# A change to a kernel

A Trainium2 kernel in raw Bass. Each change is traced through the code before it is run; then its result is given, and at the end why.

## The inputs

From the reference program:

~~~python
D_MODEL = 1024
BATCH = 1
SEQ = 1024
DEPTH = 2
N_A = DEPTH // 2
N_B = DEPTH - N_A
E_A = D_MODEL
CONV_WIDTH = 3
CONV_GROUPS = 16
N_HEADS = 8
QK_NOPE = 64
QK_ROPE = 32
V_HEAD = 64
KV_RANK = 256
Q_RANK = 384
E_B = N_HEADS * V_HEAD
ROPE_THETA = 10000.0
Q_BLOCK = 128
SOFTMAX_SCALE = 1.0 / math.sqrt(QK_NOPE + QK_ROPE)
EPS = 1e-6
kernel_name = "yoco_shortconv_mla_hybrid"
_drawn_inputs = setup_inputs
def setup_inputs(seed: int = 0) -> dict:
    key = jax.random.key(seed)
    ks = jax.random.split(key, 16)
    f32 = jnp.float32
    def w(k, shape, fan_in):
        return jax.random.normal(k, shape, f32) * (fan_in ** -0.5)
    def gain(k, shape):
        return 1.0 + 0.1 * jax.random.normal(k, shape, f32)
    x = jax.random.normal(ks[0], (BATCH, SEQ, D_MODEL), f32)
    positions = jnp.broadcast_to(jnp.arange(SEQ, dtype=jnp.int32), (BATCH, SEQ))
    return {
        "x": x,
        "positions": positions,
        "a_norm": gain(ks[1], (N_A, D_MODEL)),
        "a_w_in": w(ks[2], (N_A, D_MODEL, 4 * E_A), D_MODEL),
        "a_conv": w(ks[3], (N_A, CONV_WIDTH, E_A), CONV_WIDTH),
        "a_w_out": w(ks[4], (N_A, E_A, D_MODEL), E_A),
        "kv_norm": gain(ks[5], (D_MODEL,)),
        "w_dkv": w(ks[6], (D_MODEL, KV_RANK + QK_ROPE), D_MODEL),
        "ckv_norm": gain(ks[7], (KV_RANK,)),
        "w_ukv": w(ks[8], (KV_RANK, N_HEADS * (QK_NOPE + V_HEAD)), KV_RANK),
        "b_norm": gain(ks[9], (N_B, D_MODEL)),
        "b_w_in": w(ks[10], (N_B, D_MODEL, Q_RANK + E_B), D_MODEL),
        "b_q_norm": gain(ks[11], (N_B, Q_RANK)),
        "b_w_uq": w(ks[12], (N_B, Q_RANK, N_HEADS * (QK_NOPE + QK_ROPE)), Q_RANK),
        "b_w_out": w(ks[13], (N_B, E_B, D_MODEL), E_B),
        "final_norm": gain(ks[14], (D_MODEL,)),
    }
def setup_inputs(seed=0):
    import zlib
    import numpy as np
    out = dict(_drawn_inputs(seed))
    spreads = {}
    factors = {'kv_norm': 6.12, 'ckv_norm': 6.095, 'b_norm': 6.09, 'b_q_norm': 8.0}
    for name, (base, spread) in spreads.items():
        noise = np.random.default_rng([zlib.crc32(name.encode()), seed]).standard_normal(out[name].shape)
        drawn = base * np.exp(spread * noise) if base else spread * noise
        out[name] = __import__('jax').numpy.asarray(drawn.astype(out[name].dtype))
    for name, factor in factors.items():
        out[name] = (out[name] * factor).astype(out[name].dtype)
    return out
~~~

## The kernel

This version passes the check below. Parts that the changes do not touch are left out, as marked.

~~~python
from contextlib import ExitStack
import numpy as np
import concourse.bass as bass
from concourse import mybir
F32 = mybir.dt.float32
F32R = mybir.dt.float32r
BF16 = mybir.dt.bfloat16
I32 = mybir.dt.int32
ALU = mybir.AluOpType
ACT = mybir.ActivationFunctionType
AX_X = mybir.AxisListType.X
P = 128
S = 1024
D = 1024
KC = D // P
TB = S // P
HALF = 512
CONV_WIDTH = 3
HEADS = 8
PAIRS = HEADS // 2
NOPE, ROPE, VH = 64, 32, 64
RH = ROPE // 2
KV_RANK, Q_RANK = 256, 384
CKV, CQ = KV_RANK // P, Q_RANK // P
GC = HEADS * VH // P
SCALE = 1.0 / float(np.sqrt(np.float64(NOPE + ROPE)))
EPS = 1e-6
# ... lines 28 to 58 left out
def trunk(nc, x, positions, a_norm, a_w_in, a_conv, a_w_out, kv_norm, w_dkv, ckv_norm, w_ukv,
          b_norm, b_w_in, b_q_norm, b_w_uq, b_w_out, final_norm, const, out):
    x_d = x.rearrange("a (t p) d -> p (a t) d", p=P)
    out_d = out.rearrange("a (t p) d -> p (a t) d", p=P)
# ... lines 63 to 68 left out
    w_bo_d = b_w_out.rearrange("a (k p) n -> p (a k) n", p=P)
    x2_d = nc.dram_tensor("x2_scratch", [S, D], F32, kind="Internal").ap()
    x2_d = x2_d.rearrange("(t p) d -> p t d", p=P)
    with ExitStack() as ctx:
        def sem(name):
            return ctx.enter_context(nc.semaphore(name))
# ... lines 75 to 87 left out
        ssq = const_sb("ssq", [P, 2 * TB])
        msq = const_sb("msq", [P, 2 * TB])
        rms = const_sb("rms", [P, 2 * TB])
# ... lines 91 to 96 left out
        def at(name, kib, shape, dt=F32):
            return nc.alloc_sbuf_tensor_at(name, shape, dt, offset=arena + kib * K)
# ... lines 99 to 148 left out
        rs_wide = at("rs_wide", 88, [P, TB, 2, VH])
        gs = at("gs", 92, [P, S])
        og = at("og", 112, [P, GC, S])
        u_raw = at("u_raw", 64, [P, 10, P])
# ... lines 153 to 166 stand in the diff
        ones = cst[:, C_ONE:C_ONE + 1]
        ps = ctx.enter_context(nc.psum_tensor("ps", [P, 4, 2 * HALF], F32))
        s_ident = sem("identity_in")
        s_ga = sem("a_norm_in")
# ... lines 171 to 221 left out
        s_pjv = sem("proj_evac_dve")
        s_sphi = sem("split_hi")
        s_splo = sem("split_lo")
        s_s = sem("scores_done")
# ... lines 226 to 228 left out
        s_t = sem("p_transposed")
# ... lines 230 to 236 left out
        s_og = sem("og_done")
        s_ogh = sem("og_hi")
        s_ogl = sem("og_lo")
        s_wb = [sem("wb_in0"), sem("wb_in1")]
# ... lines 241 to 247 stand in the diff
        s_fm = sem("final_ms_half")
        s_fms = sem("final_ms")
        s_fr = sem("final_rsqrt")
        s_y = sem("y_normed")
        s_out = [sem("out_written0"), sem("out_written1")]
# ... lines 253 to 255 left out
        b_tiles += [("b", c * P, g_b) for c in range(CQ + GC)]
# ... lines 257 to 265 left out
        def tile_done(n):
            return n + 3
        def slot_free(n):
            return n + 1
# ... lines 270 to 275 stand in the diff
            def load_w_in(j, t, part):
                sp.dma_start(raw[:, t % 2], w_in_d[:, :, bass.ds(j * P + (part * D - P), P)]
                             ).then_inc(s_raw[t % 2], 16)
            def rows(n, source):
                return g_rows[G_OFF[n]:G_OFF[n] + source.shape[0], :], source
            sp.dma_start(cst[:, C_ID:C_ID + P], const[:, C_ID:C_ID + P]).then_inc(s_ident, 16)
            sp.dma_start(*rows(0, a_norm.rearrange("a (k p) -> (a k) p", p=P))).then_inc(s_ga, 16)
            load_w_in(1, 0, 1)
            for t in range(4):
                sp.dma_start(x_in[:, t, :], x_d[:, t, :]).then_inc(s_x[t], 16)
            load_w_in(1, 1, 2)
            for t in range(4, TB):
                sp.dma_start(x_in[:, t, :], x_d[:, t, :]).then_inc(s_x[t], 16)
            others = [rows(1, kv_norm.rearrange("(k p) -> k p", p=P)),
# ... lines 290 to 295 left out
            for dst, src in others:
                sp.dma_start(dst, src).then_inc(s_const, 16)
            for t, part in ((2, 3), (3, 0)):
                sp.wait_ge(s_wlo, slot_free(t))
                load_w_in(1, t, part)
            with sp.Fori(2, KC + 1) as j:
                for t, part in enumerate((1, 2, 3, 0)):
                    sp.wait_ge(s_wlo, slot_free(4 * j + (t - 4)))
                    load_w_in(j, t, part)
            with sp.Fori(1, KC // 2 + 1) as i:
                for t in range(2):
                    sp.wait_ge(s_wlo, slot_free(2 * i + (OUT0 + t - 2)))
                    sp.dma_start(raw[:, t], w_out_d[:, :, bass.ds(i * 2 * P + (t - 2) * P, P)]
                                 ).then_inc(s_raw[t], 16)
            def load_b(e):
                kind, col, _ = b_tiles[e]
                n = B0 + e
                sp.wait_ge(s_wlo, slot_free(n))
                dst = raw[:, n % 2]
                if kind == "rope":
                    cols = [(0, col, ROPE), (ROPE, col + RH, RH), (ROPE + RH, col, RH)]
# ... lines 317 to 319 left out
                else:
                    src = w_dkv_d if kind == "dkv" else w_b_d
                    sp.dma_start(dst, src[:, :, col:col + P]).then_inc(s_raw[n % 2], 16)
            def write_x2(t):
                sp.wait_ge(s_x2s, t + 1)
                sp.dma_start(x2_d[:, t, :], x2_st[t % 2][:]).then_inc(s_x2w[t % 2], 16)
            load_b(0)
            load_b(1)
            sp.wait_ge(s_tile, tile_done(B0 - 1))
            sp.dma_start(pos_i[:], positions[0:1, :].broadcast_to([P, S])).then_inc(s_pos, 16)
# ... lines 330 to 334 left out
            def load_pair(c):
                per = NOPE + ROPE
                for odd, base_col in ((0, 0), (1, P // 2)):
# ... lines 338 to 340 left out
                    for to, frm, m in parts:
                        sp.dma_start(u_raw[:, odd * CQ:(odd + 1) * CQ, to:to + m],
                                     w_uq_d[:, :, bass.ds(c * 2 * per + odd * per + frm, m)]
                                     ).then_inc(s_u, 16)
                for what in range(2):
                    for odd in range(2):
                        sp.dma_start(u_raw[:, 2 * CQ + what * CKV:2 * CQ + (what + 1) * CKV,
                                           odd * NOPE:(odd + 1) * NOPE],
                                     w_ukv_d[:, :, bass.ds(c * 4 * NOPE + (2 * odd + what) * NOPE, NOPE)]
                                     ).then_inc(s_u, 16)
            load_pair(0)
            sp.wait_ge(s_clo, CKV + CQ)
            sp.dma_start(g_f[:], final_norm.rearrange("(a d) -> a d", a=1).broadcast_to([P, D])
                         ).then_inc(s_gf, 16)
# ... lines 355 to 418 stand in the diff
                for half in halves:
                    if half == 1 and mid is not None:
                        mid()
                    cols = slice(half * HALF, (half + 1) * HALF)
                    for k in range(nk):
                        if before is not None and half == halves[0]:
                            before(k)
                        for i, (w, z) in enumerate(((wh, xh), (wh, xl), (wl, xh))):
                            mm = nc.tensor.matmul(dst[:, cols], w(k), z(k, cols),
                                                  start=(k == 0 and i == 0),
                                                  stop=(k == nk - 1 and i == 2))
                return mm
# ... lines 431 to 434 left out
            def widened(dst, wide):
                for t in range(TB):
                    mm = nc.tensor.transpose(dst[:, t * P:(t + 1) * P], wide[:, t, :], ident)
                return mm
            def square_sums(dst, of, first):
                for t in range(TB):
                    mm = nc.tensor.matmul(dst[:, first + t:first + t + 1], of[:, t * P:(t + 1) * P],
# ... lines 442 to 449 left out
            def x_units(first, last):
                for u in range(first, last):
# ... lines 452 to 455 left out
                    for t in range(4):
                        if k == 0:
                            pe.wait_ge(s_x[4 * half + t], 16)
                        mm = nc.tensor.transpose(bank[:, t * P:(t + 1) * P],
                                                 x_in[:, 4 * half + t, k * P:(k + 1) * P], ident)
                    mm.then_inc(s_xtp, 1)
# ... lines 462 to 510 left out
            def stream_back(t):
                if t >= 1:
                    pe.wait_ge(s_x2s, t)
                for k in range(KC):
                    mm = nc.tensor.transpose(ps[:, 3, k * P:(k + 1) * P],
# ... lines 516 to 520 left out
            def rotated_key():
                pe.wait_ge(s_kr, 1)
                pe.wait_ge(s_cn, CKV + CQ)
                for half in range(2):
                    mm = nc.tensor.matmul(ps[:, 3, half * HALF:(half + 1) * HALF],
# ... lines 526 to 548 left out
            def project(name, c, bank):
                dst = ps[:, bank // 2, bank % 2 * HALF:(bank % 2 + 1) * HALF]
                half = int(name[-1])
                cols = slice(half * HALF, (half + 1) * HALF)
                if name[0] == "r":
                    for t in range(4):
                        mm = nc.tensor.transpose(dst[:, t * P:(t + 1) * P],
                                                 rs_wide[:, 4 * half + t].rearrange("p a b -> p (a b)"),
                                                 ident)
                elif name[:2] == "vt":
                    for t in range(4):
                        kb = 4 * half + t
                        mm = nc.tensor.transpose(dst[:, t * P:(t + 1) * P],
                                                 v_t[:, kb * P:(kb + 1) * P], ident)
                else:
                    first, nk = {"qe": (0, CQ), "qo": (CQ, CQ), "k": (2 * CQ, CKV),
                                 "v": (2 * CQ + CKV, CKV)}[name[:-1]]
                    for k in range(nk):
# ... lines 567 to 569 left out
                        for i, (w, z) in enumerate(passes):
                            mm = nc.tensor.matmul(dst, w[:, first + k, :], z,
                                                  start=(k == 0 and i == 0),
                                                  stop=(k == nk - 1 and i == 2))
                mm.then_inc(s_pj, 1)
            def scores(h, g, q):
                width = (g + 1) * 2 * P
                qs = slice((2 * g + q) * P, (2 * g + q + 1) * P)
                for at0 in range(0, width, HALF):
                    w = min(HALF, width - at0)
                    dst = ps[:, q, at0:at0 + w]
                    last = at0 + w == width
                    for i, (a, b) in enumerate(((q_h, k_h), (q_h, k_l), (q_l, k_h))):
                        mm = nc.tensor.matmul(dst, a[h][:, qs], b[h][:, at0:at0 + w],
                                              start=(i == 0), stop=(i == 2 and not last))
                    if last:
                        mm = nc.tensor.matmul(ps[:, q, width - 2 * P:width], identb[:], maskb[:, q, :],
                                              start=False, stop=True)
                mm.then_inc(s_s, 1)
# ... lines 589 to 591 left out
            for i, name in enumerate(PROJ):
                if i >= 4:
                    was = PROJ[i - 4]
                    if was in BY_ACT:
                        pe.wait_ge(s_pja, act_count(None, was))
                    else:
                        pe.wait_ge(s_pjv, dve_count(None, was))
                if name == "qe0":
                    pe.wait_ge(s_clo, CKV + CQ)
                if name == "vt0":
                    pe.wait_ge(s_pja, act_count(None, "v1"))
                project(name, None, PRO_BANKS[i % 4])
            pe.wait_ge(s_ev, evacuated(LAST))
            pe.wait_ge(s_splo, split_done(0, "qe"))
            pe.wait_ge(s_krlo, 2)
            scores(0, 3, 0)
# ... lines 608 to 613 stand in the diff
                    if i == 0:
                        pe.wait_ge(s_exp, 16 * c + (2 * step + 2))
                    pe.wait_ge(s_tl, 20 * c + (n + 1))
                    for j in range(2):
                        for q in range(2):
                            kb = 2 * i + j
                            mm = nc.tensor.transpose(
                                ps[:, 2, (n % 2) * HALF + (2 * j + q) * P:
                                   (n % 2) * HALF + (2 * j + q + 1) * P],
                                prob[q][:, kb * P:(kb + 1) * P], ident)
                    mm.then_inc(s_t, 1)
                def score(step, q):
                    nxt = next_scores(step, last)
                    if nxt is not None:
                        nh, ng, number = nxt
                        if q == 0 and step == 3:
                            pe.wait_ge(s_splo, split_done(c, "qo"))
                        if q == 0 and step == 7:
                            pe.wait_ge(s_splo, 6 + split_done(c, "qe"))
                        pe.wait_ge(s_exp, 16 * c + (number + q - 1))
                        scores(nh, ng, q)
                def times_v(step):
                    h, g = STEPS[step]
                    pe.wait_ge(s_o, 8 * c + (step + 1))
                    pe.wait_ge(s_splo, split_done(c, "vo" if h else "ve"))
                    for kb in range(2 * g + 2):
                        if kb % 2 == 0:
                            pe.wait_ge(s_tl, 20 * c + (2 + t_before(step) + kb // 2 + 1))
                        for part in (pt_h[step % 2], pt_l[step % 2]):
                            mm = nc.tensor.matmul(ps[:, 3, 0:2 * P], vv[h][:, kb, :], part[:, kb, :],
                                                  start=(kb == 0 and part is pt_h[step % 2]),
# ... lines 645 to 654 stand in the diff
                            pe.wait_ge(s_pja, act_count(c, was))
                        else:
                            pe.wait_ge(s_pjv, dve_count(c, was, last))
                    if name == "k0":
                        pe.wait_ge(s_ulo, c + 2)
                    if name == "vt0":
                        pe.wait_ge(s_pja, act_count(c, "v1"))
                    project(name, c, 7)
                for step, (_, g) in enumerate(STEPS):
                    before, after = units_of(step, last)
# ... lines 665 to 676 left out
                    if step == 7:
                        times_v(step)
                    for name in after[1:]:
                        unit(name)
# ... lines 681 to 706 stand in the diff
                return nc.scalar.activation(dst, src, ACT.Copy, **more)
            def weight_hi(n, slot):
                act.wait_ge(s_tile, slot_free(n))
                copy(w_h[:, slot], raw[:, slot]).then_inc(s_whi, 1)
            act.wait_ge(s_gtp, 1)
            copy(gt[:, 0:KC], ps[:, 2, 0:KC]).then_inc(s_gt, 1)
            def x_hi(u):
                half, k = u // KC, u % KC
                bank = ps[:, 2 + u % 4 // 2, u % 2 * HALF:(u % 2 + 1) * HALF]
                act.wait_ge(s_xtp, u + 1)
                copy(act_h[:, k, half * HALF:(half + 1) * HALF], bank).then_inc(s_xhi, 1)
# ... lines 718 to 725 left out
            for t in range(TB):
                nc.scalar.activation(junk[:, t, :], x_in[:, t, :], ACT.Square,
                                     accum_out=ssq[:, t:t + 1]).then_inc(s_xsq, 1)
# ... lines 729 to 731 left out
            copy(gt[:, KC:], ps[:, 2, KC:G_ROWS]).then_inc(s_gt, 1)
            act.wait_ge(s_rt, 1)
            copy(r_bc[:], ps[:, 3]).then_inc(s_rsb, 1)
# ... lines 735 to 740 left out
            with act.Fori(0, KC) as j:
# ... lines 742 to 748 left out
                copy(y_h[:, j, :], cv[:]).then_inc(s_yhi, 1)
            def stream(i, t, last):
# ... lines 751 to 758 left out
                copy(act_h[:, m, :], xt[:, m, :]).then_inc(s_x2hi, 1)
# ... lines 760 to 811 left out
            copy(k_h[0][NOPE:P, :], ps[NOPE:P, 3]).then_inc(s_krhi, 1)
            copy(k_h[1][0:NOPE, :], ps[0:NOPE, 3]).then_inc(s_krhi, 1)
            def proj_evac(name, c):
# ... lines 815 to 819 left out
                act.wait_ge(s_pj, pj_count(c, name))
                if c is not None and name == "k0":
                    act.wait_ge(s_splo, split_done(c, "ko"))
                if c is not None and name == "vt0":
                    act.wait_ge(s_splo, split_done(c, "vo"))
                if name[:2] == "vt":
                    dst = v_f[:, 4 * half:4 * half + 4, :].rearrange("p a b -> p (a b)")
                else:
                    dst = (k_f if name[0] == "k" else v_t)[:, half * HALF:(half + 1) * HALF]
                copy(dst, src).then_inc(s_pja, 1)
            def split_hi(what):
                odd = 1 if what[1] == "o" else 0
                rows = slice(NOPE, P) if odd else slice(0, NOPE)
# ... lines 833 to 839 left out
            for name in PROJ:
                proj_evac(name, None)
                if name == "k1":
                    act.wait_ge(s_pja, act_count(None, "k1"))
                    split_hi("ke")
                if name == "qe1":
                    act.wait_ge(s_pjv, dve_count(None, "qe1"))
# ... lines 847 to 858 left out
            act.wait_ge(s_pja, act_count(None, "vt1"))
            split_hi("ve")
            def attention(c, last):
                def o_low(step):
                    act.wait_ge(s_pv, 8 * c + (step + 1))
# ... lines 864 to 870 stand in the diff
                        n = t_before(step) + i
                        act.wait_ge(s_t, 20 * c + (n + 1))
                        copy(pt_h[step % 2][:, 2 * i:2 * i + 2, :].rearrange("p a b -> p (a b)"),
                             ps[:, 2, n % 2 * HALF:(n % 2 + 1) * HALF]).then_inc(s_th, 1)
                    nxt = next_scores(step, last)
                    def next_exp(q):
                        number = nxt[2]
                        if q == 0:
                            act.wait_ge(s_t, 20 * c + (t_before(step) + g + 1))
# ... lines 880 to 882 left out
                    for i in range(min(2, g + 1)):
                        hi(i)
                    for name in before:
                        proj_evac(name, c)
                    for i in range(2, g + 1):
# ... lines 888 to 890 left out
                        hi(i)
                    if step == 0:
                        if not last:
                            act.wait_ge(s_u, 192 * c + 384)
                            act.wait_ge(s_pj, 12 * c + 10)
                            copy(u_h[:], u_raw[:]).then_inc(s_uhi, 1)
# ... lines 897 to 902 stand in the diff
                    if step == 3 and not last:
                        act.wait_ge(s_s, 16 * c + 8)
                        act.wait_ge(s_pja, act_count(c, "k1"))
                        split_hi("ke")
                    if step == 4 and not last:
                        act.wait_ge(s_pjv, dve_count(c, "qe1"))
                        split_hi("qe")
# ... lines 910 to 937 stand in the diff
            attention(PAIRS - 1, True)
            for t in range(TB):
                for half in range(2):
                    cols = slice(half * HALF, (half + 1) * HALF)
                    n = 2 * t + half
# ... lines 943 to 949 stand in the diff
            def rsqrt(first, n, waited):
                pool.wait_ge(s_ms, waited)
                nc.gpsimd.tensor_tensor(rms[:, first:first + n], msq[:, first:first + n],
                                        cst[:, C_POW:C_POW + 1].broadcast_to([P, n]),
                                        ALU.pow).then_inc(s_pow, 1)
            def weight_gain(n, fill, slot, gain):
                pool.wait_ge(s_raw[slot], fill)
                nc.gpsimd.tensor_tensor(raw[:, slot], raw[:, slot],
                                        gain.unsqueeze(2).broadcast_to([P, KC, P]), ALU.mult
# ... lines 959 to 980 left out
            def split_lo(what, number):
                odd = 1 if what[1] == "o" else 0
                rows = slice(NOPE, P) if odd else slice(0, NOPE)
                pool.wait_ge(s_sphi, number + 1)
                if not isinstance(number, int) or number > 0:
                    pool.wait_ge(s_splo, number)
                if what[0] == "q":
                    dst, src, hi = q_l[odd][:], q_f[odd][:], q_h[odd][:]
                elif what[0] == "k":
                    dst, src, hi = k_l[odd][rows, :], k_f[rows, :], k_h[odd][rows, :]
                else:
                    dst, src = vv[odd][:, :, VH:2 * VH], v_f[:, :, odd * VH:(odd + 1) * VH]
                    hi = vv[odd][:, :, 0:VH]
                nc.gpsimd.tensor_tensor(dst, src, hi.bitcast(F32), ALU.subtract).then_inc(s_splo, 1)
            for number, what in enumerate(("ke", "qe", "ve")):
                split_lo(what, number)
            def widen(c, done):
                pool.wait_ge(s_rr, c + 1)
                pool.wait_ge(s_splo, done)
# ... lines 1000 to 1025 left out
        def _(dve):
            tt, ts, stt = nc.vector.tensor_tensor, nc.vector.tensor_scalar, nc.vector.scalar_tensor_tensor
# ... lines 1028 to 1043 left out
            def x_lo(u):
                half, k = u // KC, u % KC
                cols = slice(half * HALF, (half + 1) * HALF)
# ... lines 1047 to 1138 left out
            rows = slice(0, 2 * ROPE)
# ... lines 1140 to 1154 left out
            def rotary_tables():
# ... lines 1156 to 1160 left out
                tt(zk[:], zk[:], tq[1][rows, :], ALU.mult).then_inc(s_kr, 1)
# ... lines 1162 to 1196 left out
            tt(u_l[:], u_raw[:], u_h[:].bitcast(F32), ALU.subtract).then_inc(s_ulo, 1)
            evacuate(8)
            for k in range(CQ):
# ... lines 1200 to 1203 left out
                tt(cq_l[k][:], zc[:, CKV + k, :], cq_h[:, k, :].bitcast(F32), ALU.subtract
                   ).then_inc(s_clo, 1)
            evacuate(9)
            dve.wait_ge(s_krhi, 2)
            tt(k_l[0][NOPE:P, :], ps[NOPE:P, 3], k_h[0][NOPE:P, :].bitcast(F32), ALU.subtract
               ).then_inc(s_krlo, 1)
# ... lines 1210 to 1215 stand in the diff
                cols = slice(half * HALF, (half + 1) * HALF)
                bank = PRO_BANKS[PROJ.index(name) % 4] if c is None else 7
                src = ps[:, bank // 2, bank % 2 * HALF:(bank % 2 + 1) * HALF]
                dve.wait_ge(s_pj, pj_count_last(name) if last else pj_count(c, name))
                if name[0] == "r":
                    tt(gs[:, cols], src, gate[:, c, cols], ALU.mult).then_inc(s_pjv, 1)
                    return
                odd = 1 if name[1] == "o" else 0
                if c is not None and half == 0:
                    dve.wait_ge(s_splo, split_done(c, "qo" if odd else "qe"))
                tt(q_f[odd][:, cols], src, tq[odd][:, cols], ALU.mult).then_inc(s_pjv, 1)
            for name in PROJ:
                proj_evac(name, None)
            def row_max(number, c, step, q):
                slot = 2 * (step % 2) + q
                g = STEPS[step % 8][1]
                dve.wait_ge(s_s, 16 * c + (number + 1))
# ... lines 1233 to 1235 left out
                ts(smaxn[:, slot:slot + 1], smax[:, slot:slot + 1], -SCALE, None, ALU.mult
# ... lines 1237 to 1239 left out
            def attention(c, last):
                def o_add(step):
                    h, g = STEPS[step]
                    if step == 0:
                        dve.wait_ge(s_og, c + 1)
                    dve.wait_ge(s_om, 8 * c + (step + 1))
                    tt(o_t[h * VH:(h + 1) * VH, g * 2 * P:(g + 1) * 2 * P], ps[0:VH, 3, 0:2 * P],
# ... lines 1247 to 1254 stand in the diff
                    def lo(i):
                        n = t_before(step) + i
                        dve.wait_ge(s_th, 20 * c + (n + 1))
                        dst = pt_l[step % 2][:, 2 * i:2 * i + 2, :].rearrange("p a b -> p (a b)")
                        hi = pt_h[step % 2][:, 2 * i:2 * i + 2, :].rearrange("p a b -> p (a b)")
                        tt(dst, ps[:, 2, n % 2 * HALF:(n % 2 + 1) * HALF], hi.bitcast(F32),
                           ALU.subtract).then_inc(s_tl, 1)
# ... lines 1262 to 1266 left out
                    if nxt is not None:
                        row_max(nxt[2], c, step + 1, 0)
                        row_max(nxt[2] + 1, c, step + 1, 1)
                    for name in before:
                        proj_evac(name, c, last)
                    for i in range(2, g + 1):
                        lo(i)
# ... lines 1274 to 1287 stand in the diff
                        proj_evac(name, c, last)
                if last:
# ... lines 1290 to 1326 stand in the diff
_INS = ["x", "positions", "a_norm", "a_w_in", "a_conv", "a_w_out", "kv_norm", "w_dkv", "ckv_norm",
        "w_ukv", "b_norm", "b_w_in", "b_q_norm", "b_w_uq", "b_w_out", "final_norm"]
def kernel(**inputs):
    import concourse.bacc as bacc
# ... lines 1331 to 1343 left out
~~~

## The check

Each version is built for the chip and then run in the instruction-level simulator with its race detector on. The run must end, and the outputs must be finite and agree with the reference within bounds. A version can fail by a data race, a semaphore race, a deadlock, NaN or inf, wrong values, a read of memory that it has not written, or a refusal by the build. The simulator fills memory that was never written with NaN and refuses most reads of bytes that still belong to an earlier tile.

## Change 1, to the kernel above

~~~diff
--- before.py
+++ after.py
@@ -153,14 +153,15 @@
         u_h = at("u_h", 69, [P, 10, P], F32R)
         u_l = at("u_l", 74, [P, 10, P], F32R)
         o_lo = at("o_lo", 180, [VH, 2 * P])
-        og_h = at("og_h", 0, [P, GC, S], F32R)
-        og_l = at("og_l", 16, [P, GC, S], F32R)
+        og_h = at("og_h", 188, [P, GC - 1, S], F32R)
+        og_l = at("og_l", 160, [P, GC - 1, S], F32R)
+        og_h3 = at("og_h3", 0, [P, S], F32R)
+        og_l3 = at("og_l3", 4, [P, S], F32R)
         wb_raw = [at("wb_raw0", 205, [P, D]), at("wb_raw1", 209, [P, D])]
         wb_h = at("wb_h", 140, [P, GC, D], F32R)
         wb_l = at("wb_l", 64, [P, GC, D], F32R)
         g_f = at("g_f", 128, [P, D])
-        x2_r = [at("x2_r0", 48, [P, D]), at("x2_r1", 52, [P, D])]
-        x3 = [at("x3_0", 40, [P, D]), at("x3_1", 44, [P, D])]
+        x3 = [at(f"x3_{t}", o, [P, D]) for t, o in enumerate((132, 136, 156, 172, 201, 213, 176, 112))]
         x3_sq = at("x3_sq", 56, [P, D])
         y_out = [at("y_out0", 32, [P, D]), at("y_out1", 36, [P, D])]
         ident = cst[:, C_ID:C_ID + P]
@@ -241,7 +242,9 @@
         s_wbh = sem("wb_hi")
         s_wbl = sem("wb_lo")
         s_gf = sem("gf_in")
-        s_x2r = [sem("x2_read0"), sem("x2_read1")]
+        s_x2r = [sem(f"x2_read{t}") for t in range(TB)]
+        s_f = sem("early_product")
+        s_fx = sem("early_added")
         s_fin = sem("last_product")
         s_x3 = sem("x3_done")
         s_x3q = sem("x3_squared")
@@ -270,6 +273,43 @@
         def evacuated(n):
             return n + 5
         CONSTS = 6
+        STEPS = [(h, g) for h in range(2) for g in (3, 0, 2, 1)]
+        UNITS = {1: (["k0"], ["k1"]), 2: (["v0"], ["qe0"]), 3: ([], ["qe1"]), 4: (["v1"], ["qo0"]),
+                 5: ([], ["vt0"]), 6: (["qo1"], ["vt1"]), 7: ([], ["r0", "r1"])}
+        EARLY = 4
+        LAST_UNITS = {3: ([], ["f0"]), 4: (["f1"], ["f2"]), 5: (["f3"], ["f4"]),
+                      6: (["f5"], ["f6"]), 7: (["f7"], ["r0", "r1"])}
+        LAST_ORDER = (4, 5, 0, 6, 1, 7, 2, 3)
+        PROJ = [u for s in range(1, 7) for part in UNITS[s] for u in part]
+        ORDER = PROJ + ["r0", "r1"]
+        BY_ACT = ("k0", "k1", "v0", "v1", "vt0", "vt1")
+        BY_DVE = ("qe0", "qe1", "qo0", "qo1", "r0", "r1")
+        PRO_BANKS = (2, 3, 4, 5)
+        def units_of(step, last):
+            return (LAST_UNITS if last else UNITS).get(step, ([], []))
+        def pj_count(c, name):
+            if c is None:
+                return PROJ.index(name) + 1
+            return 12 * c + (10 + ORDER.index(name) + 1)
+        def pj_count_last(name):
+            return 10 + 12 * (PAIRS - 1) + ("r0", "r1").index(name) + 1
+        def act_count(c, name):
+            return BY_ACT.index(name) + 1 if c is None else 6 * c + (6 + BY_ACT.index(name) + 1)
+        SPLITS = ("ke", "qe", "ve", "ko", "vo", "qo")
+        def dve_count(c, name, last=False):
+            if c is None:
+                return BY_DVE.index(name) + 1
+            if last:
+                return 4 + 6 * (PAIRS - 1) + ("r0", "r1").index(name) + 1
+            return 6 * c + (4 + BY_DVE.index(name) + 1)
+        def next_scores(step, last):
+            if step < 7:
+                return STEPS[step + 1] + (2 * (step + 1),)
+            return None if last else STEPS[0] + (16,)
+        def t_before(step):
+            return sum(g + 1 for _, g in STEPS[:step])
+        def split_done(c, what):
+            return 6 * c + (SPLITS.index(what) + 1)
         block = ctx.enter_context(nc.Block())
         @block.sync
         def _(sp):
@@ -355,64 +395,39 @@
             with sp.Fori(0, PAIRS - 1) as c:
                 sp.wait_ge(s_ulo, c + 1)
                 load_pair(c + 1)
+            def load_wb(k):
+                sp.dma_start(wb_raw[k % 2][:], w_bo_d[:, k, :]).then_inc(s_wb[k % 2], 16)
+            def load_x2(t):
+                sp.dma_start(x3[t][:], x2_d[:, t, :]).then_inc(s_x2r[t], 16)
             sp.wait_ge(s_pj, 10 + 12 * (PAIRS - 1))
-            for k in range(GC):
-                if k >= 2:
-                    sp.wait_ge(s_wbl, k - 1)
-                sp.dma_start(wb_raw[k % 2][:], w_bo_d[:, k, :]).then_inc(s_wb[k % 2], 16)
+            load_wb(0)
+            load_wb(1)
             for w in s_x2w:
                 sp.wait_ge(w, 16 * TB // 2)
-            sp.wait_ge(s_t, 20 * PAIRS)
-            def write_out(t):
-                sp.wait_ge(s_y, t + 1)
-                sp.dma_start(out_d[:, t, :], y_out[t % 2][:]).then_inc(s_out[t % 2], 16)
-            for t in range(TB):
-                if t >= 2:
-                    sp.wait_ge(s_x3, 2 * (t - 1))
-                sp.dma_start(x2_r[t % 2][:], x2_d[:, t, :]).then_inc(s_x2r[t % 2], 16)
-                if t >= 2:
-                    write_out(t - 2)
-            write_out(TB - 2)
+            for t in (4, 5, 2, 3):
+                load_x2(t)
+            sp.wait_ge(s_pjv, 4 + 6 * (PAIRS - 1))
+            load_x2(0)
+            load_x2(1)
+            for k in range(2, GC):
+                sp.wait_ge(s_wbl, k - 1)
+                load_wb(k)
+            sp.wait_ge(s_splo, split_done(PAIRS - 1, "vo"))
+            load_x2(6)
+            sp.wait_ge(s_ogl, 1)
+            load_x2(7)
+            def write_out(i):
+                sp.wait_ge(s_y, i + 1)
+                sp.dma_start(out_d[:, LAST_ORDER[i], :], y_out[i % 2][:]).then_inc(s_out[i % 2], 16)
+            for i in range(TB - 1):
+                write_out(i)
             for half in range(2):
                 cols = slice(half * HALF, (half + 1) * HALF)
                 sp.wait_ge(s_y, TB + half)
-                sp.dma_start(out_d[:, TB - 1, cols], y_out[(TB - 1) % 2][:, cols]
+                sp.dma_start(out_d[:, LAST_ORDER[-1], cols], y_out[(TB - 1) % 2][:, cols]
                              ).then_inc(s_out[(TB - 1) % 2], 16)
             sp.wait_ge(s_out[0], 16 * TB // 2)
             sp.wait_ge(s_out[1], 16 * (TB // 2 + 1))
-        STEPS = [(h, g) for h in range(2) for g in (3, 0, 2, 1)]
-        UNITS = {1: (["k0"], ["k1"]), 2: (["v0"], ["qe0"]), 3: ([], ["qe1"]), 4: (["v1"], ["qo0"]),
-                 5: ([], ["vt0"]), 6: (["qo1"], ["vt1"]), 7: ([], ["r0", "r1"])}
-        PROJ = [u for s in range(1, 7) for part in UNITS[s] for u in part]
-        ORDER = PROJ + ["r0", "r1"]
-        BY_ACT = ("k0", "k1", "v0", "v1", "vt0", "vt1")
-        BY_DVE = ("qe0", "qe1", "qo0", "qo1", "r0", "r1")
-        PRO_BANKS = (2, 3, 4, 5)
-        def units_of(step, last):
-            return UNITS.get(step, ([], [])) if not last or step == 7 else ([], [])
-        def pj_count(c, name):
-            if c is None:
-                return PROJ.index(name) + 1
-            return 12 * c + (10 + ORDER.index(name) + 1)
-        def pj_count_last(name):
-            return 10 + 12 * (PAIRS - 1) + ("r0", "r1").index(name) + 1
-        def act_count(c, name):
-            return BY_ACT.index(name) + 1 if c is None else 6 * c + (6 + BY_ACT.index(name) + 1)
-        SPLITS = ("ke", "qe", "ve", "ko", "vo", "qo")
-        def dve_count(c, name, last=False):
-            if c is None:
-                return BY_DVE.index(name) + 1
-            if last:
-                return 4 + 6 * (PAIRS - 1) + ("r0", "r1").index(name) + 1
-            return 6 * c + (4 + BY_DVE.index(name) + 1)
-        def next_scores(step, last):
-            if step < 7:
-                return STEPS[step + 1] + (2 * (step + 1),)
-            return None if last else STEPS[0] + (16,)
-        def t_before(step):
-            return sum(g + 1 for _, g in STEPS[:step])
-        def split_done(c, what):
-            return 6 * c + (SPLITS.index(what) + 1)
         @block.tensor
         def _(pe):
             def products(dst, wh, wl, xh, xl, nk, before=None, halves=(0, 1), mid=None):
@@ -608,6 +623,16 @@
             pe.wait_ge(s_pja, 6)
             pe.wait_ge(s_pjv, 4)
             scores(0, 3, 1)
+            def last_products(dst, t, half, chunks, starts, stops):
+                rows = slice(t * P, (t + 1) * P)
+                cols = slice(half * HALF, (half + 1) * HALF)
+                for k in chunks:
+                    oh, ol = (og_h3, og_l3) if k == GC - 1 else (og_h[:, k, :], og_l[:, k, :])
+                    for i, (a, b) in enumerate(((oh, wb_h), (oh, wb_l), (ol, wb_h))):
+                        mm = nc.tensor.matmul(dst, a[:, rows], b[:, k, cols],
+                                              start=(starts and k == chunks[0] and i == 0),
+                                              stop=(stops and k == chunks[-1] and i == 2))
+                return mm
             def attention(c, last):
                 def turn(step, i):
                     n = t_before(step) + i
@@ -645,10 +670,23 @@
                                                   stop=(kb == 2 * g + 1 and part is pt_l[step % 2]))
                     mm.then_inc(s_pv, 1)
                 def unit(name):
+                    if name[0] == "f":
+                        n = int(name[1:])
+                        if n == 0:
+                            pe.wait_ge(s_wbl, GC - 1)
+                            pe.wait_ge(s_ogl, GC - 1)
+                            pe.wait_ge(s_pjv, 6 * c + 4)
+                        else:
+                            pe.wait_ge(s_fx, n)
+                        last_products(ps[:, 3, HALF:], n // 2, n % 2, range(GC - 1), True, True
+                                      ).then_inc(s_f, 1)
+                        return
                     if name == "r0":
                         pe.wait_ge(s_rsw, c + 1)
-                    if name == "k0" or (last and name == "r0"):
+                    if name == "k0":
                         pe.wait_ge(s_pjv, 6 * c + 4)
+                    elif last and name == "r0":
+                        pe.wait_ge(s_fx, 2 * EARLY)
                     else:
                         was = ORDER[ORDER.index(name) - 1]
                         if was in BY_ACT:
@@ -681,26 +719,19 @@
             with pe.Fori(0, PAIRS - 1) as c:
                 attention(c, False)
             attention(PAIRS - 1, True)
-            def last_products(t, half, chunks):
-                rows = slice(t * P, (t + 1) * P)
-                cols = slice(half * HALF, (half + 1) * HALF)
-                for k in chunks:
-                    for i, (a, b) in enumerate(((og_h, wb_h), (og_h, wb_l), (og_l, wb_h))):
-                        mm = nc.tensor.matmul(ps[:, t % 2, cols], a[:, k, rows], b[:, k, cols],
-                                              start=(k == 0 and i == 0),
-                                              stop=(k == GC - 1 and i == 2))
-                return mm
             pe.wait_ge(s_wbl, GC)
-            pe.wait_ge(s_ogl, GC - 1)
-            for t in range(2):
+            for i in range(2):
                 for half in range(2):
-                    last_products(t, half, range(GC - 1))
+                    last_products(ps[:, i, half * HALF:(half + 1) * HALF], LAST_ORDER[i], half,
+                                  range(GC - 1), True, False)
             pe.wait_ge(s_ogl, GC)
-            for t in range(TB):
+            for i, t in enumerate(LAST_ORDER):
+                some = i < 2 or t < EARLY
                 for half in range(2):
-                    if t >= 2:
-                        pe.wait_ge(s_x3, 2 * (t - 2) + half + 1)
-                    last_products(t, half, range(GC) if t >= 2 else (GC - 1,)).then_inc(s_fin, 1)
+                    if i >= 2:
+                        pe.wait_ge(s_x3, 2 * (i - 2) + half + 1)
+                    last_products(ps[:, i % 2, half * HALF:(half + 1) * HALF], t, half,
+                                  (GC - 1,) if some else range(GC), i >= 2, True).then_inc(s_fin, 1)
         @block.scalar
         def _(act):
             def copy(dst, src, **more):
@@ -864,7 +895,10 @@
                     copy(o_lo[:], ps[VH:P, 3, 0:2 * P]).then_inc(s_om, 1)
                 def og_hi(k):
                     act.wait_ge(s_og, k + 2)
-                    copy(og_h[:, k, :], og[:, k, :]).then_inc(s_ogh, 1)
+                    copy(og_h3[:] if k == GC - 1 else og_h[:, k, :], og[:, k, :]).then_inc(s_ogh, 1)
+                def wb_hi(k):
+                    act.wait_ge(s_wb[k % 2], 16 * (k // 2 + 1))
+                    copy(wb_h[:, k, :], wb_raw[k % 2][:]).then_inc(s_wbh, 1)
                 for step, (h, g) in enumerate(STEPS):
                     before, after = units_of(step, last)
                     def hi(i):
@@ -897,6 +931,9 @@
                         act.wait_ge(s_pja, 6 * c + 6)
                         split_hi("ko")
                         split_hi("vo")
+                        if last:
+                            og_hi(0)
+                            og_hi(1)
                     if step == 1:
                         act.wait_ge(s_pjv, 6 * c + 4)
                         split_hi("qo")
@@ -910,28 +947,28 @@
                     if step == 7 and not last:
                         act.wait_ge(s_pja, act_count(c, "vt1"))
                         split_hi("ve")
-                    if last and 1 <= step <= GC:
-                        k = step - 1
-                        act.wait_ge(s_wb[k % 2], 16 * (k // 2 + 1))
-                        copy(wb_h[:, k, :], wb_raw[k % 2][:]).then_inc(s_wbh, 1)
+                    if last and step == 1:
+                        wb_hi(0)
+                        wb_hi(1)
+                    if last and step == 3:
+                        wb_hi(2)
+                    if last and step == 5:
+                        wb_hi(3)
                     if nxt is not None and g != 3:
                         next_exp(0)
                         if step == 7:
                             o_low(6)
                         next_exp(1)
-                    if last and step == 7:
-                        act.wait_ge(s_s, 16 * PAIRS)
-                        og_hi(0)
+                    if last and step == 2:
+                        og_hi(2)
                     if 1 <= step < 7 or (last and step == 7):
                         o_low(step - 1)
                     for name in after:
                         proj_evac(name, c)
-                    if last and step == 7:
-                        og_hi(1)
                     if step == 7:
                         o_low(step)
                     if last and step == 7:
-                        og_hi(2)
+                        act.wait_ge(s_s, 16 * PAIRS)
                         og_hi(3)
             with act.Fori(0, PAIRS - 1) as c:
                 attention(c, False)
@@ -943,7 +980,7 @@
                     act.wait_ge(s_x3, n + 1)
                     if n >= 2:
                         act.wait_ge(s_x3q, n - 1)
-                    nc.scalar.activation(x3_sq[:, cols], x3[t % 2][:, cols], ACT.Square,
+                    nc.scalar.activation(x3_sq[:, cols], x3[LAST_ORDER[t]][:, cols], ACT.Square,
                                          accum_out=ssq[:, n:n + 1]).then_inc(s_x3q, 1)
         @block.gpsimd
         def _(pool):
@@ -1210,6 +1247,13 @@
             tt(k_l[1][0:NOPE, :], ps[0:NOPE, 3], k_h[1][0:NOPE, :].bitcast(F32), ALU.subtract
                ).then_inc(s_krlo, 1)
             def proj_evac(name, c, last=False):
+                if name[0] == "f":
+                    n = int(name[1:])
+                    part = x3[n // 2][:, n % 2 * HALF:(n % 2 + 1) * HALF]
+                    dve.wait_ge(s_f, n + 1)
+                    dve.wait_ge(s_x2r[n // 2], 16)
+                    tt(part, part, ps[:, 3, HALF:], ALU.add).then_inc(s_fx, 1)
+                    return
                 if name not in BY_DVE:
                     return
                 half = int(name[-1])
@@ -1247,8 +1291,8 @@
                        o_lo[:], ALU.add).then_inc(s_o, 1)
                 def og_lo(k):
                     dve.wait_ge(s_ogh, k + 1)
-                    tt(og_l[:, k, :], og[:, k, :], og_h[:, k, :].bitcast(F32), ALU.subtract
-                       ).then_inc(s_ogl, 1)
+                    hi, to = (og_h3[:], og_l3[:]) if k == GC - 1 else (og_h[:, k, :], og_l[:, k, :])
+                    tt(to, og[:, k, :], hi.bitcast(F32), ALU.subtract).then_inc(s_ogl, 1)
                 for step, (h, g) in enumerate(STEPS):
                     nxt = next_scores(step, last)
                     before, after = units_of(step, last)
@@ -1274,14 +1318,13 @@
                     if step == 0 and not last:
                         dve.wait_ge(s_uhi, c + 2)
                         tt(u_l[:], u_raw[:], u_h[:].bitcast(F32), ALU.subtract).then_inc(s_ulo, 1)
-                    if last and step == 7:
-                        og_lo(0)
                     if step >= 1:
                         o_add(step - 1)
                     for name in after[:1]:
                         proj_evac(name, c, last)
-                    if last and step == 7:
-                        og_lo(1)
+                    if last and step in (1, 2, 3):
+                        dve.wait_ge(s_splo, split_done(c, "qo"))
+                        og_lo(step - 1)
                     if step == 7:
                         o_add(step)
                     for name in after[1:]:
@@ -1290,37 +1333,35 @@
                     dve.wait_ge(s_pjv, dve_count(c, "r1", last))
                     dve.wait_ge(s_o, 8 * c + 9)
                     tt(og[:, c, :], o_t[:], gs[:], ALU.mult).then_inc(s_og, 1)
-                    og_lo(2)
                     og_lo(3)
             dve.wait_ge(s_gsilu, GC)
             with dve.Fori(0, PAIRS - 1) as c:
                 attention(c, False)
             attention(PAIRS - 1, True)
-            def normed(t, cols):
-                dve.wait_ge(s_fr, t + 1)
-                if t == 0:
+            def normed(i, cols):
+                dve.wait_ge(s_fr, i + 1)
+                if i == 0:
                     dve.wait_ge(s_gf, 16)
-                if t >= 2:
-                    dve.wait_ge(s_out[t % 2], 16 * (t // 2))
-                stt(y_out[t % 2][:, cols], x3[t % 2][:, cols], rms[:, t:t + 1], g_f[:, cols],
+                if i >= 2:
+                    dve.wait_ge(s_out[i % 2], 16 * (i // 2))
+                stt(y_out[i % 2][:, cols], x3[LAST_ORDER[i]][:, cols], rms[:, i:i + 1], g_f[:, cols],
                     ALU.mult, ALU.mult).then_inc(s_y, 1)
-            for t in range(TB):
-                dve.wait_ge(s_x2r[t % 2], 16 * (t // 2 + 1))
-                if t >= 2:
-                    dve.wait_ge(s_y, t - 1)
+            dve.wait_ge(s_fx, 2 * EARLY)
+            for i, t in enumerate(LAST_ORDER):
+                dve.wait_ge(s_x2r[t], 16)
                 for half in range(2):
                     cols = slice(half * HALF, (half + 1) * HALF)
-                    dve.wait_ge(s_fin, 2 * t + half + 1)
-                    tt(x3[t % 2][:, cols], x2_r[t % 2][:, cols], ps[:, t % 2, cols], ALU.add
+                    dve.wait_ge(s_fin, 2 * i + half + 1)
+                    tt(x3[t][:, cols], x3[t][:, cols], ps[:, i % 2, cols], ALU.add
                        ).then_inc(s_x3, 1)
-                    if t >= 1 and half == 0:
-                        normed(t - 1, slice(0, D))
-                dve.wait_ge(s_x3q, 2 * t + 1)
-                ts(msq[:, 0:1], ssq[:, 2 * t:2 * t + 1], 1.0 / D, EPS, ALU.mult, ALU.add
+                    if i >= 1 and half == 0:
+                        normed(i - 1, slice(0, D))
+                dve.wait_ge(s_x3q, 2 * i + 1)
+                ts(msq[:, 0:1], ssq[:, 2 * i:2 * i + 1], 1.0 / D, EPS, ALU.mult, ALU.add
                    ).then_inc(s_fm, 1)
-                dve.wait_ge(s_x3q, 2 * t + 2)
-                dve.wait_ge(s_fm, t + 1)
-                stt(msq[:, 1:2], ssq[:, 2 * t + 1:2 * t + 2], 1.0 / D, msq[:, 0:1], ALU.mult, ALU.add
+                dve.wait_ge(s_x3q, 2 * i + 2)
+                dve.wait_ge(s_fm, i + 1)
+                stt(msq[:, 1:2], ssq[:, 2 * i + 1:2 * i + 2], 1.0 / D, msq[:, 0:1], ALU.mult, ALU.add
                     ).then_inc(s_fms, 1)
             normed(TB - 1, slice(0, HALF))
             normed(TB - 1, slice(HALF, D))
~~~

### Trace

1. The diff, hunk by hunk.
- Buffers: `og_h` and `og_l` shrink to three chunks at KiB 188 and 160. `og_h3` and `og_l3` hold chunk 3 at 0 and 4. `x2_r` goes, and `x3` becomes eight tiles of 4 KiB.
- Semaphores: `s_x2r` grows to eight; `s_f` and `s_fx` are new.
- The tables (`STEPS` to `split_done`) move above the block. `LAST_UNITS` brings units f0 to f7; `EARLY = 4` and `LAST_ORDER` are new.
- Sync queue: `load_wb` and `load_x2` are placed early, and outputs follow `LAST_ORDER`.
- Tensor: `last_products` takes `dst`; f units write `ps[:, 3, HALF:]` and increment `s_f`; the tail is reordered.
- Scalar: `og_hi` moves to steps 0, 2 and 7; `wb_hi` moves to steps 1, 3 and 5.
- Vector: `proj_evac` gets an f branch; `og_lo(0..2)` move to steps 1 to 3; the tail uses `x3[t]` in place.

2. Buffer spans. `og_h` is 3 * 1024 * 4 bytes, so 188–200. `og_l` is 160–172. The x3 tiles lie at 132–136, 136–140, 156–160, 172–176, 201–205, 213–217, 176–180 and 112–116. `wb_raw` is 205–213, `wb_h` 140–156, `wb_l` 64–80, `g_f` 128–132, `o_lo` 180–181. The only overlap of a new range with another of the printed buffers is `x3[7]` with `og[:, 0, :]` (112–116). `load_x2(7)` follows `sp.wait_ge(s_ogl, 1)`. That increment comes from `og_lo(0)`, which reads `og[:, 0]` after `og_hi(0)` has read it, so the overlap is ordered. The earlier owners of 132–140, 156–180, 188–205 and 213–217 are in lines left out, as are the base of the arena and its end.

3. Does `og_h3` at 0 overwrite something live? The old code wrote 0–32 after `act.wait_ge(s_s, 16 * PAIRS)`. The new code keeps that wait before `og_hi(3)`. `og_l3` is written by `og_lo(3)`, which waits `s_ogh` at 4, behind that copy. Both lie inside a range that the old version reused under the same condition.

4. Are the early `og_hi` calls satisfiable? `og_hi(k)` waits `s_og` at k + 2. `o_add(0)` of pair c waits `s_og` at c + 1, so one increment precedes pair 0 and each pair adds one. After pair 2, `s_og` is 4. Thus `og_hi(0)`, `(1)` and `(2)` need 2, 3 and 4, all present in pair 3. `og_hi(3)` needs 5, which pair 3's final multiply gives at the end of step 7; the scalar queue reaches it after everything else in step 7. No circle there.

5. The weight path. `wb_hi(0)` and `wb_hi(1)` run at step 1 on loads gated by `s_pj` at 46. `wb_hi(2)` at step 3 needs `s_wb[0]` at 32, so `load_wb(2)`, so `s_wbl` at 1. Where GpSimd issues its four low parts is left out. The old scalar order also blocked at step 3 on `s_wbl` at 1 and at step 4 on 2, so the first two low parts precede anything that needs step 7. The third, now needed at f0, cannot be placed from the printed lines.

6. Bank of the f units. `ps[:, 3, HALF:]` is the bank of `project(name, c, 7)`, while P times V uses `ps[:, 3, 0:2 * P]`, another bank. f0 waits `pe.wait_ge(s_pjv, 6 * c + 4)`, which at c = 3 is 22, equal to pair 2's r1 evacuation: 6 * 2 + 4 + 6 = 22. Later f units wait `s_fx` at n, so the previous read is finished. r0 waits `s_fx` at 8. The bank is safely handed over, provided the vector engine performs its evacuations.

7. f0 on both queues, by hand. GC is 8 * 64 // 128 = 4, so GC - 1 = 3. The tensor queue at f0 holds
`pe.wait_ge(s_ogl, GC - 1)`, that is `s_ogl` >= 3, before `last_products(...).then_inc(s_f, 1)`.
`s_ogl` is incremented only by `og_lo`. In the last pair the vector queue's tail of each step reads, in this order:
`o_add(step - 1)`, then `for name in after[:1]: proj_evac(name, c, last)`, then `if last and step in (1, 2, 3):` ... `og_lo(step - 1)`.
- Step 1: `LAST_UNITS` has no entry, so `after` is empty; `og_lo(0)` makes `s_ogl` 1.
- Step 2: no entry either; `og_lo(1)` makes it 2.
- Step 3: `LAST_UNITS[3]` is `([], ["f0"])`, so `after[:1]` is `["f0"]`. `proj_evac("f0")` issues `dve.wait_ge(s_f, 1)` first; only afterwards does `og_lo(2)` raise `s_ogl` to 3.

8. Can something else break this circle? The Trainium skill's PSUM page says that VectorE queues are strict FIFO, so `og_lo(2)` cannot pass the wait on `s_f`. `s_f` has one source, the f units, and f0 is the first of them. The old code's four `og_lo` calls are all visible as removed or kept lines, so no hidden call adds to `s_ogl`; pairs 0 to 2 never call it. The tensor call for `after[:1]` is in lines left out, but its absence would leave `s_f` at 0 as well. Hence the tensor engine waits for `s_ogl` at 3 with the value 2, and the vector engine waits for `s_f` at 1 with the value 0. This holds on every schedule.

9. Remaining places. In the tail, `last_products` for i < 2 opens the group with chunks 0 to 2, and chunk 3 continues with `starts` false; i = 0, 1 are t = 4, 5, at or above EARLY, so their sums hold all four chunks. For t = 0 to 3, `x3[t]` already has chunks 0 to 2 added and the tail adds chunk 3 with `start` true, since i >= 2. The sums are right. `ps[:, i % 2]` reuse waits `s_x3` at 2 * (i - 2) + half + 1, matching the vector increments. `proj_evac` for f names on the scalar engine runs through lines 815 to 819, left out.

10. DMA counts. Each `s_x2r[t]` has a single load and is waited at 16. `s_out[1]` takes three full writes and two halves, 80 in all, equal to 16 * 5. `s_y` reaches TB - 1 before the halves, and the final waits are TB and TB + 1. These agree.

11. Weighing. Unseen owners of the new ranges leave a race or space refusal possible, but nothing printed shows one. The circle between f0's product and `og_lo(2)` in step 3 of the last pair is certain and ends the run before any output is written. The forecast is a deadlock.

Verdict before the run: it deadlocks (chance of passing: 3 in 100).

### Result

The version deadlocked.

~~~text
DeadlockException: Deadlock detected!
simulate(): machine quiescent with 9 timeline(s) still parked — deadlock:
  Core 0: DVE waits for PE, PE waits for DVE.
  The program has branches, so an instruction said to be still to come may never run.
  Core 0: DVE is stuck at I-4432 (EventSemaphore, just before kernel.py:1255): early_product (Sem193) is 0 and must be >= 1. PE I-2521 (Matmult, kernel.py:632) would add 1, but comes 9 instructions after I-2512, where PE is stuck; 7 more instructions would add to it.
  Core 0: PE is stuck at I-2512 (EventSemaphore, just before kernel.py:632): og_lo (Sem179) is 2 and must be >= 3. DVE I-4436 (TensorTensor, kernel.py:1295) would add 1, but comes 3 instructions after I-4432, where DVE is stuck; 1 more instruction would add to it.
  Core 0: SP is stuck at I-385 (DMACopy, kernel.py:421): y_normed (Sem201) is 0 and must be >= 1. DVE I-4539 (TensorScalarPtr, kernel.py:1347) would add 1, but comes 60 instructions after I-4432, where DVE is stuck; 8 more instructions would add to it.
  Core 0: ACT is stuck at I-3498 (Activation, kernel.py:738): p_transposed (Sem169) is 70 and must be >= 71. PE I-2527 (Matmult, kernel.py:645) would add 1, but comes 14 instructions after I-2512, where PE is stuck; 9 more instructions would add to it.
  Core 0: PL is stuck at I-3747 (TensorTensor, kernel.py:1055
~~~

## Trying a fix

Steps 7 and 8 found it: DVE at I-4432 wants `early_product` (`s_f`) >= 1 and PE at I-2512 wants `og_lo` (`s_ogl`) >= 3, value 2. `og_lo(2)`, I-4436, must precede `proj_evac("f0")`; PE then finds 3 without giving up any wait.

~~~diff
--- before.py
+++ after.py
@@ -1321,9 +1321,9 @@
                     if step >= 1:
                         o_add(step - 1)
-                    for name in after[:1]:
-                        proj_evac(name, c, last)
                     if last and step in (1, 2, 3):
                         dve.wait_ge(s_splo, split_done(c, "qo"))
                         og_lo(step - 1)
+                    for name in after[:1]:
+                        proj_evac(name, c, last)
                     if step == 7:
                         o_add(step)
~~~

`og_lo(2)` needs `s_ogh` at 3, which ACT supplies at step 2; ACT was already parked in step 4, at `s_t` 71. PE had passed its wait on `s_wbl`, so f0 can run. No count or buffer changes. The remaining risk lies in what never ran: f1 to f7 around left-out lines, `wb_hi(3)`, the reordered tail and its races. Those printed waits agree, so a pass is likelier than not. Chance of passing: 80 in 100.

The patched version passed the check.

The pass confirms that f0 to f7, `wb_hi(3)` and the reordered tail run through in the simulator; the patched version was not run on a chip. The patch cures the fault: `og_lo(2)` now precedes the wait on f0. It gives up no part of the change, since f0's evacuation must in any case wait for the increment from `og_lo(2)`.

## Why change 1 failed

The deciding rule is in the code and the message: an engine's later instruction cannot satisfy a wait that its own earlier instruction depends on. The Trainium skill's PSUM page also calls the VectorE queue strict FIFO. A chip would hang too by the same order (not run there). The original kernel had no f units, and its tensor wait on `s_ogl` stood after `attention`.

The trace in hindsight. Steps 7 and 8 decided it, and they hold.

Step 5 left open whether the third low part of the weights exists at f0. The first result settles that: PE is stuck on `s_ogl`, which comes after `pe.wait_ge(s_wbl, GC - 1)` in f0, so that wait had been met.

Steps 2 and 11 left open the unseen owners of the new ranges and a refusal for space. The build went through, and the patched version differs only in the place of the `og_lo` block, so its pass closes both in the simulator. Step 8's unseen tensor call is confirmed by I-2512. Step 9 left the scalar engine's handling of f names to unseen lines; the run of the patched version closes it there.

To carry over. When a product is moved earlier and a second engine evacuates it, list the waits in front of the product and check that the evacuating engine issues every increment they need from it before its own wait for that product, counting values up to that step.
